# Two-layer modulated transformer: attention, MLP, S5 state-space mixing and GLU

A Trainium2 kernel in Tile, and a series of changes to it. Each change is traced through the code, then its result is given.

The activations stay in SBUF as three `x` tiles of 384 columns each, and weights stream in by DMA into rotating tiles whose tags have a fixed number of slots. `mm3` builds a product from high and low float32r parts with three matmuls that accumulate in one PSUM bank; ScalarE and VectorE evacuate the results and, together with GpSimd, normalise and combine them. Long jobs are written as generators, so that `mod_bank` (the modulation vectors) and `s5_prep` (the state-space tables stored in DRAM) are emitted in steps between other work. Dependencies between the writers and readers of each tile order the engines, and a tile waits for a free slot of its tag at its first write. The two PSUM banks of tag "st" are shared by all the small jobs.

## The inputs

The reference program's inputs, by name, type and shape:

~~~text
x_prompt: float32 [1, 128, 1024]
x_sample: float32 [1, 1024, 1024]
cache_k: float32 [1, 1, 128, 4, 64]
cache_v: float32 [1, 1, 128, 4, 64]
state_ssm: float32 [1, 1, 2, 2, 64, 64]
c: float32 [1, 1024]
c_ctx: float32 [1024]
norm1_g: float32 [2, 1024]
norm2_g: float32 [2, 1024]
w_mod: float32 [2, 1024, 6144]
b_mod: float32 [2, 6144]
w_qkv: float32 [1, 1024, 1536]
w_o: float32 [1, 1024, 1024]
attn_sink: float32 [1, 16]
ssm_lam_re: float32 [1, 2, 64, 64]
ssm_lam_im: float32 [1, 2, 64, 64]
ssm_log_dt: float32 [1, 2, 64]
ssm_b_re: float32 [1, 2, 64, 64, 16]
ssm_b_im: float32 [1, 2, 64, 64, 16]
ssm_c_re: float32 [1, 2, 64, 16, 64]
ssm_c_im: float32 [1, 2, 64, 16, 64]
ssm_d: float32 [1, 1024]
glu_w_a: float32 [1, 1024, 1024]
glu_w_b: float32 [1, 1024, 1024]
mlp_w1: float32 [2, 1024, 4096]
mlp_w2: float32 [2, 4096, 1024]
final_norm_g: float32 [1024]
~~~

## The kernel

This version passes the check below. Parts that the changes do not touch are left out, as marked.

~~~python
import math
from contextlib import ExitStack
from itertools import chain
import numpy as np
import concourse.bass as bass
import concourse.tile as tile
from concourse import mybir
F32 = mybir.dt.float32
F32R = mybir.dt.float32r
BF16 = mybir.dt.bfloat16
AF = mybir.ActivationFunctionType
ALU = mybir.AluOpType
AX = mybir.AxisListType
PSUM = bass.MemoryType.PSUM
DRAM = bass.MemoryType.DRAM
I32 = mybir.dt.int32
D = 1024
KT = 8
NCH = 3
CW = 384
HD = 64
DFF = 4096
EPS = 1e-6
NEG = -1e30
SCALE = 0.125
YS = [range(7), (), (0,2,4,6), (1,3,5), range(1, 8), (1,3,5,7), (2,4,6)]
class Body:
    def __init__(self, tc, a, o, ctx, stop=None):
        self.tc, self.nc, self.a, self.o, self.ctx, self.stop = tc, tc.nc, a, o, ctx, stop
    def pieces(self, c):
        return [(0, CW, 0)] if c < 2 else [(0, 256, 0), (256, CW, 1)]
    def mm3(self, out, lh, ll, rh, rl, first, last):
        mm = self.nc.tensor.matmul
        mm(out, lh, rh, start=first, stop=False)
        mm(out, lh, rl, start=False, stop=False)
        mm(out, ll, rh, start=False, stop=last)
    def split(self, h, l, src, ceng, seng):
        (ceng.copy if ceng is self.nc.scalar else ceng.tensor_copy)(h, src)
        seng.tensor_tensor(out=l, in0=src, in1=h, op=ALU.subtract)
    def consts(self):
        nc, a = self.nc, self.a
        p = self.ctx.enter_context(self.tc.tile_pool(name="consts", bufs=1))
        self.cp = p
        self.R = self.ctx.enter_context(self.tc.tile_pool(name="rot", bufs=2))
        self.N = self.ctx.enter_context(self.tc.tile_pool(name="norm", bufs=3))
        self.H = self.ctx.enter_context(self.tc.tile_pool(name="hbuf", bufs=1))
        self.st = self.ctx.enter_context(self.tc.tile_pool(name="stps", bufs=2, space=PSUM))
        self.rb = {}
        self.x = [p.tile([128, KT, CW], F32, name=f"x{c}") for c in range(NCH)]
        self.csil = p.tile([128, KT, 32], F32, name="csil")
        cin = p.tile([128, KT, 2], F32, name="cin")
        nc.sync.dma_start(cin, a["cc"])
        self.prm = p.tile([128, 3, 64], F32, name="prm")
        self.s0 = p.tile([128, 2, 64], F32, name="s0")
        self.ones = p.tile([128, 1], F32, name="ones")
        nc.vector.memset(self.ones, 1.0)
        nc.vector.memset(self.csil, 0.0)
        sg = p.tile([128, KT, 2], F32, name="sg")
        nc.scalar.activation(sg, cin, AF.Sigmoid)
        nc.vector.tensor_tensor(out=self.csil[:, :, 0:2], in0=cin, in1=sg, op=ALU.mult)
        self.ident = p.tile([128, 128], F32, name="ident")
        self.bmod = p.tile([128, 2, 48], F32, name="bmod")
        self.gn = p.tile([128, 5, KT], F32, name="gn")
        self.zs = p.tile([128, 64, 3], F32, name="zs")
        self.fin = p.tile([128, 2, 64], F32, name="fin")
        self.eye = p.tile([128, 16], F32, name="eye")
        self.dcol = p.tile([128, 32], F32, name="dcol")
        self.dram = self.ctx.enter_context(self.tc.tile_pool(name="scratch", bufs=1, space=DRAM))
        self.mod = [p.tile([128, 48, 2], F32, name=f"mod{i}") for i in range(2)]
        self.gs = [[p.tile([128, KT, 2], F32, name=f"gs{i}{j}") for j in range(2)] for i in range(2)]
    def small_loads(self):
        nc, a = self.nc, self.a
        for t, n in ((self.ident, "ident"), (self.gn, "gn"), (self.bmod, "bmod"),
                     (self.eye, "eye16"), (self.dcol, "ssm_d"), (self.prm, "ssm_lam"), (self.s0, "ssm_s0")):
            nc.sync.dma_start(t, a[n])
    def tt(self, name, dt=F32):
        return self.N.tile([128, CW], dt, name=name, tag="tt", bufs=3)
    def bank(self, name):
        return self.st.tile([128, 512], F32, name=name, tag="st", bufs=2)
    F0, F1 = 2, 3
    LOW = 0
    LA = 2
    PACT = 1
    ST1 = 1
    CC = 1
    SA = 16
    LU = 1
    HU = 0
    HT = 100
    YQ = 0
    HZ = 0
    YD = 1
    UD = 4
    SC = 4
    ND = 2
    HK = 4000
    HM = 4000
    ST2 = 7
    def wload(self, src, cols, kind, ceng=None, seng=None):
        nc = self.nc
        raw = self.R.tile([128, cols], F32, name="wr", tag="wr", bufs=2)
        nc.sync.dma_start(raw, src)
        w = self.R.tile([128, 2, cols], F32R, name=kind, tag=kind, bufs=2)
        self.split(w[:, 0, :], w[:, 1, :], raw, ceng or nc.scalar, seng or nc.vector)
        return w
    def two_tiles(self, pool, name):
        return pool.tile([128, 2, 2, CW], F32R, name=name, tag="ot", bufs=4)
    def mod_bank(self, layer, b, pool, tag, bufs, ng, sbpool, sbtag, burst=KT):
        nc = self.nc
        sb = sbpool.tile([128, 512], F32, name="modsb", tag=sbtag)
        for k0 in range(0, KT, burst):
            ps = self.bank("modps")
            for kt in range(k0, k0 + burst):
                ws = []
                for g2 in range(4 // ng):
                    w = pool.tile([128, ng, 512], F32, name="wm", tag=tag, bufs=bufs)
                    nc.sync.dma_start(w, self.a["w_mod"][layer, b, kt, :, ng * g2:ng * g2 + ng])
                    ws.append(w)
                with self.tc.high_priority(offset=self.HM):
                    for g2 in reversed(range(4 // ng)):
                        for g in range(ng):
                            r = 32 * (ng * g2 + g)
                            nc.tensor.matmul(ps[r:r + 32, :], self.csil[:, kt, :], ws[g2][:, g, :],
                                             start=kt == k0, stop=kt == k0 + burst - 1)
                if kt < k0 + burst - 1:
                    yield
            if k0 == 0:
                nc.scalar.copy(sb, ps)
            else:
                nc.vector.tensor_tensor(out=sb, in0=sb, in1=ps, op=ALU.add)
            yield
        pt = self.bank("modpt")
        for q in range(4):
            nc.tensor.transpose(pt[:, 128 * q:128 * q + 128], sb[:, 128 * q:128 * q + 128], self.ident)
        src = pt.rearrange("p (q g r) -> p g q r", q=4, g=4)[:, :, :, 0:2]
        m = self.mod[layer]
        bm = self.bmod[:, layer, 16 * b:16 * b + 16].rearrange("p (g q) -> p g q", q=4)
        nc.vector.tensor_tensor(out=m[:, 16 * b:16 * b + 16, :].rearrange("p (g q) s -> p g q s", q=4),
                                in0=src, in1=bm[:, :, :, None].to_broadcast([128, 4, 4, 2]), op=ALU.add)
        if b == 0:
            self.make_gs(layer, 0)
        if b == 2:
            self.make_gs(layer, 1)
        yield
    def make_gs(self, layer, j):
        nc = self.nc
        sc = self.mod[layer][:, 24 * j + 8:24 * j + 16, :]
        g = self.gn[:, 2 * j + layer, :]
        nc.vector.scalar_tensor_tensor(out=self.gs[layer][j], in0=sc, scalar=1.0,
                                       in1=g[:, :, None].to_broadcast([128, KT, 2]),
                                       op0=ALU.add, op1=ALU.mult)
    def shift(self, layer, j, kt, s):
        return self.mod[layer][:, 24 * j + kt, s:s + 1]
    def gate(self, layer, j, kt, s):
        return self.mod[layer][:, 24 * j + 16 + kt, s:s + 1]
    def norm_stats(self, c, step=2):
        nc = self.nc
        x = self.x[c]
        rb = self.N.tile([128, CW], F32, name="rb", tag="rb", bufs=3)
        self.rb[c] = rb
        acc = self.N.tile([128, CW], F32, name="nacc", tag="nacc", bufs=1)
        for kt in range(KT):
# ... lines 163 to 169 left out
            if kt % step == step - 1:
                yield
        ps = self.bank("nps")
        for z in (acc, sq):
            for j in range(3):
                nc.tensor.matmul(ps[:, j:j + 1], z[:, 128 * j:128 * j + 128], self.ones,
                                 start=z is acc and j == 0, stop=z is sq, skip_group_check=True)
        st = self.N.tile([128, 4, 3], F32, name="nst", tag="nst", bufs=2)
        v, s, r, t = (st[:, i, :] for i in range(4))
# ... lines 179 to 183 left out
        nc.vector.scalar_tensor_tensor(out=r, in0=t, scalar=1.5, in1=r, op0=ALU.add, op1=ALU.mult)
        pb = self.bank("nrb")
        for j in range(3):
            nc.tensor.transpose(pb[:, 128 * j:128 * j + 128], r[:, j:j + 1].to_broadcast([128, 128]), self.ident)
        nc.scalar.copy(rb, pb[:, 0:CW])
        yield
    def norm_apply(self, c, layer, j, h):
        nc = self.nc
        for kt in range(KT):
            t = self.tt("nt")
            for lo, hi, s in self.pieces(c):
                sh = self.shift(layer, j, kt, s)
                nc.vector.scalar_tensor_tensor(out=t[:, lo:hi], in0=self.x[c][:, kt, lo:hi],
                                               scalar=self.gs[layer][j][:, kt, s:s + 1],
                                               in1=self.rb[c][:, lo:hi], op0=ALU.mult, op1=ALU.mult)
                nc.scalar.activation(h[kt][0][:, lo:hi], t[:, lo:hi], AF.Identity, bias=sh)
                nc.vector.scalar_tensor_tensor(out=h[kt][1][:, lo:hi], in0=t[:, lo:hi], scalar=sh,
                                               in1=h[kt][0][:, lo:hi], op0=ALU.add, op1=ALU.subtract)
            yield
    def h_big(self, pool, name, tag=None):
        t = pool.tile([128, 2, KT, CW], F32R, name=name, tag=tag or name)
        return [(t[:, 0, kt, :], t[:, 1, kt, :]) for kt in range(KT)]
    def h_small(self, name):
        h = []
        for i in range(4):
            t = self.two_tiles(self.R, name)
            h += [(t[:, k, 0, :], t[:, k, 1, :]) for k in range(2)]
        return h
    def rope(self, src, tab):
        nc, A = self.nc, self.A
        t1 = self.tt("rt1")
        nc.gpsimd.tensor_tensor(out=t1, in0=src, in1=tab[:, 0, :], op=ALU.mult)
        t2 = self.tt("rt2")
        nc.vector.stream_shuffle(t2, src, [(i + 16) % 32 for i in range(32)])
        nc.vector.tensor_tensor(out=t2, in0=t2, in1=tab[:, 1, :], op=ALU.mult)
        nc.vector.tensor_tensor(out=src, in0=t1, in1=t2, op=ALU.add)
    def rope_tab(self, c):
        tab = self.A.tile([128, 2, CW], F32, name="rtab", tag="rtab", bufs=1)
        self.nc.sync.dma_start(tab, self.a["rope"][c])
        return tab
    def put_k(self, m, kf, col, n):
        nc, K2 = self.nc, self.K2
        hh = self.tt("khh", F32R)
        nc.scalar.copy(hh[:, :n], kf[:, :n])
        for e in range(2):
            r = slice(64 * e, 64 * e + 64)
            nc.vector.tensor_copy(K2[0:64, 2 * m + e, col:col + n], hh[r, :n])
            nc.vector.tensor_tensor(out=K2[64:128, 2 * m + e, col:col + n], in0=kf[r, :n], in1=hh[r, :n],
                                    op=ALU.subtract)
    def k_part(self, c, m, h, wk, tab, pspool):
        nc = self.nc
        ps = pspool.tile([128, 512], F32, name="kps", tag="acc")
        for kt in range(KT):
            sl = slice(256 * kt + 128 * m, 256 * kt + 128 * m + 128)
            self.mm3(ps[:, 0:CW], wk[0][:, sl], wk[1][:, sl], h[kt][0], h[kt][1], kt == 0, kt == KT - 1)
        kf = self.A.tile([128, CW], F32, name="kf", tag="qf", bufs=2)
        nc.scalar.copy(kf, ps[:, 0:CW])
        if c == 2:
            nc.sync.dma_start(self.o["k"][m], kf[:, 256:384])
        self.rope(kf, tab)
        self.put_k(m, kf, CW * c, CW)
    def v_part(self, c, j, h, wv, pspool):
        nc = self.nc
        ps = pspool.tile([128, 512], F32, name="vps", tag="acc")
        ts = slice(128 * j, 128 * j + 128)
        for kt in range(KT):
            sl = slice(256 * kt, 256 * kt + 256)
            self.mm3(ps[:, 0:256], h[kt][0][:, ts], h[kt][1][:, ts], wv[0][:, sl], wv[1][:, sl],
                     kt == 0, kt == KT - 1)
        blk = 3 * c + j
        nc.scalar.copy(self.V[:, blk], ps[:, 0:256])
        if blk == 8:
            nc.sync.dma_start(self.o["v"], self.V[:, blk])
    def q_load(self, t):
        return self.wload(self.a["w_qo"][t], 1024, "wq")
    def q_put(self, ps, tab):
        nc = self.nc
        qf = self.A.tile([128, CW], F32, name="qf", tag="qf", bufs=2)
        nc.scalar.copy(qf, ps[:, 0:CW])
        self.rope(qf, tab)
        q = self.A.tile([128, 2, 2, CW], F32R, name="q2", tag="q2", bufs=2)
        for e in range(2):
            r, s = slice(64 * e, 64 * e + 64), slice(64 - 64 * e, 128 - 64 * e)
            nc.scalar.copy(q[r, e, 0, :], qf[r, :])
            nc.vector.tensor_tensor(out=q[r, e, 1, :], in0=qf[r, :], in1=q[r, e, 0, :], op=ALU.subtract)
            nc.sync.dma_start(q[s, e, :, :].bitcast(F32), q[r, e, :, :].bitcast(F32))
        return q
    def keys(self, n):
        if n == 8:
            return [8]
        return [b for b in (n - 1, n, n + 1) if 0 <= b <= 7] + [9]
    def s_mm(self, t, n, q):
# ... lines 276 to 280 left out
        st = B.tile([128, 5, 2], F32, name="sst", tag="sst", bufs=8)
        mx, ng, sm, es, rc = (st[:, i, :] for i in range(5))
        sps = []
        for e in range(2):
            ps = self.aps.tile([128, 512], F32, name="sps", tag="s", bufs=3)
# ... lines 286 to 315 left out
    def s_exp(self, s):
        nc = self.nc
        sps, st, nk = s
        mx, ng, sm, es, rc = (st[:, i, :] for i in range(5))
        p = self.B.tile([128, 2, 512], F32, name="pt", tag="pt", bufs=self.LA + 1)
        for e in range(2):
            nc.scalar.activation(p[:, e, :nk], sps[e][:, :nk], AF.Exp, scale=SCALE, bias=ng[:, e:e + 1],
                                 accum_out=sm[:, e:e + 1])
        nc.scalar.activation(es, es, AF.Exp)
        return p, st, nk
    def s_norm(self, s):
        nc = self.nc
        p, st, nk = s
        mx, ng, sm, es, rc = (st[:, i, :] for i in range(5))
        nc.vector.tensor_tensor(out=sm, in0=sm, in1=es, op=ALU.add)
        nc.vector.reciprocal(rc, sm)
        for e in range(2):
            nc.gpsimd.tensor_scalar(p[:, e, :nk], p[:, e, :nk], rc[:, e:e + 1], 1.0, op0=ALU.mult, op1=ALU.mult)
        return p
    def pt_mm(self, n, p):
# ... lines 336 to 338 left out
        for g in range(0, len(kb), 2):
            w = min(2, len(kb) - g)
            ps = self.aps.tile([128, 2, 2, 128], F32, name="tps", tag="tp", bufs=2)
# ... lines 342 to 344 left out
            t = self.B.tile([128, 2, 2, 128], F32, name="ptp", tag="ptp", bufs=3)
# ... lines 346 to 351 left out
    def pv(self, t, n, pts, oh, ol):
        nc = self.nc
        kb = self.keys(n)
        kv = t // 2
        j = n % 3
        ps = self.aps.tile([128, 512], F32, name="pvps", tag="pv", bufs=1)
        for i, b in enumerate(kb):
            for e in range(2):
                nc.tensor.matmul(ps[64 * e:64 * e + 64, 0:128], self.V[:, b, 64 * kv:64 * kv + 64],
                                 pts[i // 2][:, i % 2, e], start=i == 0, stop=i == len(kb) - 1)
        cs = slice(128 * j, 128 * j + 128)
        self.split(oh[:, cs], ol[:, cs], ps[:, 0:128], nc.scalar, nc.vector)
    def q_items(self, t, h, out):
        w = self.q_load(t)
        ps = self.bank("qps")
        out.append(ps)
        for kt in range(KT):
            sl = slice(128 * kt, 128 * kt + 128)
            self.mm3(ps[:, 0:CW], w[:, 0, sl], w[:, 1, sl], h[kt][0], h[kt][1], kt == 0, kt == KT - 1)
            yield
    def wo_items(self, c, half, ot):
        def load(m):
            return self.wload(self.a["w_qo"][8 + m][:, 512 * half:512 * half + 512], 512, "wo")
        w = load(0)
        for m in range(KT):
# ... lines 377 to 386 left out
            yield
    def add_x(self, c, m, ps, layer, j):
        nc = self.nc
        for lo, hi, s in self.pieces(c):
            nc.vector.scalar_tensor_tensor(out=self.x[c][:, m, lo:hi], in0=ps[:, lo:hi],
                                           scalar=self.gate(layer, j, m, s), in1=self.x[c][:, m, lo:hi],
                                           op0=ALU.mult, op1=ALU.add)
    def w_kv(self, k, w):
        nc = self.nc
        for q in range(2):
            raw = self.R.tile([128, 1024], F32, name="wr", tag="wr", bufs=2)
            sl = slice(1024 * q, 1024 * q + 1024)
            nc.sync.dma_start(raw, self.a["w_kv"][k][:, sl])
            self.split(w[0][:, sl], w[1][:, sl], raw, nc.scalar, nc.vector if k == 0 and q == 0 else nc.gpsimd)
    def attention(self):
        nc, tc, a = self.nc, self.tc, self.a
        with ExitStack() as ctx:
            A = ctx.enter_context(tc.tile_pool(name="attn", bufs=1, reuse_waits="tile"))
            self.A = A
            self.K2 = A.tile([128, 4, 1280], F32R, name="K2")
            self.V = A.tile([128, 10, 256], F32, name="V")
            self.mask = A.tile([128, 2, 128], BF16, name="mask")
            self.identb = A.tile([128, 128], BF16, name="identb")
            self.sink = A.tile([128, 16], F32, name="sink")
            self.nsink = A.tile([128, 16], F32, name="nsink")
            Q = {}
            with ExitStack() as c2:
                P = c2.enter_context(tc.tile_pool(name="pro", bufs=1, reuse_waits="tile"))
                ps = c2.enter_context(tc.tile_pool(name="props", bufs=6, space=PSUM))
                wv = [P.tile([128, 2048], F32R, name=f"wv{i}") for i in range(2)]
# ... lines 417 to 421 left out
                mk = P.tile([128, 2, 128], F32, name="mkf")
                kc = P.tile([128, 2, 128], F32, name="kc")
# ... lines 424 to 456 left out
            B = ctx.enter_context(tc.tile_pool(name="att2", bufs=2, reuse_waits="tile"))
            self.B = B
            self.aps = ctx.enter_context(tc.tile_pool(name="attps", bufs=2, space=PSUM))
# ... lines 460 to 462 left out
            NU = len(units)
            S = {}
# ... lines 465 to 467 left out
            def drain(g, n=None):
                if g is None:
                    return
                for i, _ in enumerate(g):
                    if n is not None and i == n - 1:
                        return
            def q_start(tau):
                out = []
                qgen[tau] = (self.q_items(tau % 8, h[tau // 8], out), out)
            def q_step(tau, n):
                drain(qgen[tau][0], n)
            def q_done(tau):
                drain(qgen[tau][0])
                Q[tau] = self.q_put(qgen[tau][1][0], tabs[tau // 8])
            def s_start(i):
                c, t, jj = units[i]
                S[i] = self.s_mm(t, 3 * c + jj, Q[8 * c + t])
            LA = self.LA
# ... lines 486 to 489 left out
            def modfill():
                for b in (1, 2):
                    yield from self.mod_bank(0, b, self.R, "wo", 2, 2, B, "modsb", 2)
            def pace(r, n, total):
                return (r + 1) * total // n - r * total // n
# ... lines 495 to 553 left out
    def mlp(self, layer, bg=None):
        nc, tc, a = self.nc, self.tc, self.a
        with ExitStack() as ctx:
            M = ctx.enter_context(tc.tile_pool(name=f"mlp{layer}", bufs=1, reuse_waits="tile"))
            self.M = M
            ps = ctx.enter_context(tc.tile_pool(name=f"mlpps{layer}", bufs=6, space=PSUM))
# ... lines 560 to 570 left out
            def load(name, pool, tag, src):
                w = [pool.tile([128, 2048], F32R, name=name, tag=tag, bufs=2) for _ in range(2)]
                for q in range(2):
                    sl = slice(1024 * q, 1024 * q + 1024)
                    raw = self.R.tile([128, 1024], F32, name="wr", tag="wr", bufs=2)
                    nc.sync.dma_start(raw, src[:, sl])
                    self.split(w[0][:, sl], w[1][:, sl], raw, nc.scalar, nc.vector)
                return w
# ... lines 579 to 581 left out
            def fill(where):
                with self.tc.high_priority(offset=-self.LOW):
                    for _ in range((self.F0, self.F1)[where]):
                        next(gen, None)
            for fb in range(nb):
                w2 = load("w2", M, "w2", a["w2"][layer, fb])
                acts = []
                for c in range(NCH):
                    at = self.two_tiles(self.R, "at")
                    acts.append(at)
                    for m in range(2):
                        pt = ps.tile([128, 512], F32, name="m1", tag="acc")
# ... lines 594 to 604 left out
                for c in range(NCH):
                    stats = self.norm_stats(c, 1) if fb == nb - 1 else iter(())
                    for m in range(KT):
                        pt = ps.tile([128, 512], F32, name="m2", tag="acc")
# ... lines 609 to 623 left out
            for _ in gen:
                pass
    def cmul(self, eng, o_r, o_i, ar, ai, br, bi, t, neg=False):
        eng.tensor_tensor(out=o_r, in0=ar, in1=br, op=ALU.mult)
        eng.tensor_tensor(out=t, in0=ai, in1=bi, op=ALU.mult)
        eng.tensor_tensor(out=o_r, in0=o_r, in1=t, op=ALU.subtract)
        eng.tensor_tensor(out=o_i, in0=ar, in1=bi, op=ALU.mult)
        eng.tensor_tensor(out=t, in0=ai, in1=br, op=ALU.mult)
        if neg:
            self.nc.vector.scalar_tensor_tensor(out=o_i, in0=o_i, scalar=-1.0, in1=t, op0=ALU.mult,
                                                op1=ALU.subtract)
        else:
            eng.tensor_tensor(out=o_i, in0=o_i, in1=t, op=ALU.add)
# ... lines 637 to 650 left out
    def reduce(self, x, t, q=1):
        v = self.nc.vector
        mg = 12582912.0
        v.tensor_scalar(t, x, q / (2 * math.pi), mg, op0=ALU.mult, op1=ALU.add)
        v.tensor_scalar(t, t, mg, None, op0=ALU.subtract)
        for k in (self.C1, self.C2, 2 * math.pi - self.C1 - self.C2):
            v.scalar_tensor_tensor(out=x, in0=t, scalar=-k / q, in1=x, op0=ALU.mult, op1=ALU.add)
# ... lines 658 to 683 left out
    NPA = 92
    NT = 147
    NF, NE = 21, 7
    def s5_consts(self, pa, qs):
        nc, a = self.nc, self.a
        v = nc.vector
        G = self.GQ
        w2 = self.M.tile([128, 4, 8, G], F32, name="w2", tag="pt")
        w3 = self.M.tile([128, 2, 8, G], F32, name="w3", tag="bt")
        an, tt, zz, nn = (w2[:, i] for i in range(4))
        sn, cs = (w3[:, i] for i in range(2))
        ww = self.M.tile([128, 30, G], F32, name="ww", tag="d")
# ... lines 696 to 707 left out
        t, q = an[:, 0:8, :], w2[:, 1:3, 0:8, :]
        yield
        v.memset(pr[:, 0, :], 1.0)
        v.memset(pi[:, 0, :], 0.0)
# ... lines 712 to 734 left out
        v.tensor_tensor(out=fi, in0=fi, in1=rd, op=ALU.mult)
        yield
        lo, hi = slice(0, 64), slice(64, 128)
        fe = lambda o, n: pa[:, :, o:o + n].rearrange("p g j -> p j g")
        F_r, F_i, E_r, E_i = fe(34, 21), fe(55, 21), fe(76, 7), fe(83, 7)
        nc.scalar.copy(pa[:, :, 90], fr)
        nc.scalar.copy(pa[:, :, 91], fi)
        for k, z in ((0, pr), (1, pi)):
            pg, pb = fe(9 * k, 9), fe(18 + 8 * k, 8)
            nc.scalar.copy(pg[lo], z[lo])
            nc.scalar.copy(pg[hi], z[hi, 8::-1, :])
            nc.scalar.copy(pb[lo], z[lo, 0:8, :])
            nc.scalar.copy(pb[hi], z[hi, 7::-1, :])
        f0, e0 = 10, 3
        for z, o in ((F_r, f0), (E_r, e0)):
# ... lines 750 to 768 left out
        for z_r, z_i, n in ((F_r, F_i, f0), (E_r, E_i, e0)):
            nc.scalar.copy(z_r[:, 0:n, :], z_r[:, 2 * n:n:-1, :])
            nc.scalar.mul(z_i[:, 0:n, :], z_i[:, 2 * n:n:-1, :], -1.0)
        zs = self.zs[:, qs]
# ... lines 773 to 792 left out
        v.tensor_tensor(out=zi, in0=zi, in1=t1, op=ALU.subtract)
        yield
    GB = 4
    GQ = 16
    GP = 2
    def s5_prep(self):
        nc, a, GB, NT = self.nc, self.a, self.GP, self.NT
        v, gp = nc.vector, nc.gpsimd
        self.bt_d = self.dram.tile([128, 64, 384], F32, name="bt_d")
        self.ex_d = self.dram.tile([128, 64, 2, 128], F32, name="ex_d")
        self.dt_d = self.dram.tile([128, 64, 2, NT], F32, name="dt_d")
        lo, hi = slice(0, 64), slice(64, 128)
        M = self.M
        pq = self.R.tile([128, self.GQ, self.NPA], F32, name="pq", tag="ot", bufs=4)
        for b in range(64 // GB):
            gs = slice(GB * b, GB * b + GB)
            i = GB * b % self.GQ
            if i == 0:
                yield from self.s5_consts(pq, slice(GB * b, GB * b + self.GQ))
            pa = pq[:, i:i + GB]
            bc = M.tile([128, GB, 4, 16], F32, name="bc", tag="bc")
            nc.sync.dma_start(bc, a["ssm_bc"][:, gs])
            bb = M.tile([128, 2, GB, 16], F32, name="bb", tag="bb")
            bz = M.tile([128, 2, 2, GB + 1, 16], F32, name="bz", tag="bz")
            t0 = M.tile([128, GB, 16], F32, name="t0", tag="t0")
# ... lines 818 to 821 left out
            for d, r in ((0, lo), (1, hi)):
                nc.scalar.copy(bz[r, d, :, 0:GB, :], bb[r])
            yield
            g = M.tile([128, GB, 2, 9, 16], F32, name="g", tag="g")
            sh = [128, GB, 9, 16]
            t = M.tile(sh, F32, name="t", tag="pt")
            p_r, p_i = (pa[:, :, 9 * k:9 * k + 9][:, :, :, None].to_broadcast(sh) for k in range(2))
            c_r, c_i = (bc[:, :, 2 + k, :][:, :, None, :].to_broadcast(sh) for k in range(2))
            self.cmul(v, g[:, :, 0], g[:, :, 1], p_r, p_i, c_r, c_i, t, neg=True)
            yield
            sh = [128, GB, 16, 8]
            bm = self.R.tile([128, 2, GB, 16, 8], F32, name="bm", tag="wo", bufs=2)
            for k in range(2):
                t = M.tile(sh, F32, name="t", tag="pp")
                x0, x1 = (pa[:, :, 18 + 8 * j:26 + 8 * j][:, :, None, :].to_broadcast(sh) for j in range(2))
                y0, y1 = (bb[:, j][:, :, :, None].to_broadcast(sh) for j in ((0, 1) if k == 0 else (1, 0)))
                gp.tensor_tensor(out=bm[:, k], in0=x0, in1=y0, op=ALU.mult)
                gp.tensor_tensor(out=t, in0=x1, in1=y1, op=ALU.mult)
                gp.tensor_tensor(out=bm[:, k], in0=bm[:, k], in1=t, op=ALU.subtract if k == 0 else ALU.add)
            yield
            d = M.tile([128, GB, 2, NT], F32, name="d", tag="d")
            sh = [128, GB, self.NE, self.NF]
            e = [pa[:, :, 76 + 7 * k:83 + 7 * k][:, :, :, None].to_broadcast(sh) for k in range(2)]
            f = [pa[:, :, 34 + 21 * k:55 + 21 * k][:, :, None, :].to_broadcast(sh) for k in range(2)]
            for k in range(2):
                t = M.tile(sh, F32, name="t", tag="pt")
# ... lines 848 to 850 left out
                v.tensor_tensor(out=o, in0=o, in1=t, op=ALU.subtract if k == 0 else ALU.add)
            nc.sync.dma_start(self.dt_d[:, gs], d)
            yield
            kp = self.bank("kp")
            with self.tc.high_priority(offset=self.HK):
                for k in (1, 0):
                    for d in range(2):
                        for q in range(GB):
                            r = 64 * d + 32 * q
                            nc.tensor.matmul(kp[r:r + 32, 0:128],
                                             bz[:, d, k].rearrange("p g c -> p (g c)")[:, 16 * q:16 * q + 32],
                                             g[:, q, k, d:d + 8, :].rearrange("p j c -> p (j c)"),
                                             start=k == 1, stop=k == 0)
            ks = M.tile([64, 256], F32, name="ks", tag="pp")
            nc.scalar.copy(ks[:, 112:240], kp[lo, 0:128])
            nc.scalar.copy(ks[:, 0:112], kp[hi, 0:112])
            nc.scalar.copy(ks[:, 240:256], kp[hi, 112:128])
            v.scalar_tensor_tensor(out=ks[:, 112:128], in0=self.eye[0:64], scalar=self.dcol[0:64, b:b + 1],
                                   in1=ks[:, 112:128], op0=ALU.mult, op1=ALU.add)
            v.tensor_tensor(out=ks[:, 112:128], in0=ks[:, 112:128], in1=ks[:, 240:256], op=ALU.add)
            for q in range(GB):
                w = ks[32 * q:32 * q + 16, 0:128]
                nc.sync.dma_start(self.bt_d[:, GB * b + q, 256:384],
                                  bass.AP(tensor=w.tensor, offset=w.offset, ap=[list(w.ap[0]), [16, 8], [1, 128]]))
            nc.sync.dma_start(self.ex_d[lo, gs], g[lo, :, :, 1:9, :])
            nc.sync.dma_start(self.ex_d[hi, gs], g[hi, :, :, 0:8, :])
            yield
            bt = M.tile([128, GB, 2, 128], F32, name="bt", tag="bt")
            tp = self.bank("bmt")
            for q in range(GB):
                for k in range(2):
                    nc.tensor.transpose(tp[:, 256 * q + 128 * k:256 * q + 128 * k + 128],
                                        bm[:, k, q].rearrange("p c s -> p (c s)"), self.ident)
            nc.scalar.copy(bt.rearrange("p g k m -> p (g k m)"), tp[:, 0:256 * GB])
            nc.sync.dma_start(self.bt_d[:, gs, 0:256], bt.rearrange("p g k m -> p g (k m)"))
            yield
    def s5(self):
        if isinstance(self.YD, int):
            self.YD = YS[self.YD]; self.UD = YS[self.UD]
        nc, tc, a, GB, ND, NT = self.nc, self.tc, self.a, self.GB, self.NT, self.NT - 1
        v, gp, act = nc.vector, nc.gpsimd, nc.scalar
        mm = nc.tensor.matmul
        u_d = self.dram.tile([8, 128, 8, 145], F32, name="u_d")
        y_d = self.dram.tile([8, 128, 8, 145], F32, name="y_d")
        ctx = ExitStack()
        Y = ctx.enter_context(tc.tile_pool(name="ypool", bufs=1, reuse_waits="tile"))
        yh = self.H.tile([128, 5, 1152], F32, name="yh", tag="h")
        yy = Y.tile([128, 3, 1152], F32, name="yy")
# ... lines 899 to 902 left out
        with ExitStack() as c2:
            S = c2.enter_context(tc.tile_pool(name="s5", bufs=1, reuse_waits="tile"))
            ps = c2.enter_context(tc.tile_pool(name="s5ps", bufs=2, space=PSUM))
            am = S.tile([128, NT + 2], F32, name="am")
# ... lines 907 to 911 left out
            def load_u(kt):
                hs = self.R.tile([128, 8, 145], F32, name="hs", tag="wq", bufs=2)
                act.mul(hs[:, :, 128:129], self.ident[:, 0:8][:, :, None], 0.0)
                for c in range(NCH):
                    t = self.tt("nt")
                    (gp if kt else v).tensor_tensor(out=t, in0=self.x[c][:, kt, :], in1=self.rb[c], op=ALU.mult)
                    for l, h, s in self.pieces(c):
                        k0 = 48 * c if s == 0 else 129
                        n = (h - l) // 8
                        act.activation(hs[:, ::-1, k0:k0 + n].rearrange("p s k -> p k s"),
                                       t[:, l:h].rearrange("p (k s) -> p k s", s=8), AF.Identity,
                                       scale=self.gs[1][0][:, kt, s:s + 1], bias=self.shift(1, 0, kt, s))
                u = S.tile([128, 8, 145], F32, name="u8", tag="u8", bufs=2)
                if kt in self.UD:
# ... lines 926 to 931 left out
            def load_t(b):
                gsl = slice(GB * b, GB * b + GB)
                bt = self.R.tile([128, GB, 384], F32, name="bt", tag="ot", bufs=4)
                nc.sync.dma_start(bt, self.bt_d[:, gsl])
                D = self.R.tile([128, GB, 2, ND], F32, name="D", tag="ot", bufs=4) if b % 2 == 0 else \
                    S.tile([128, GB, 2, ND], F32, name="D", tag="D", bufs=2)
                nc.sync.dma_start(D, self.dt_d[:, gsl])
                ex = self.R.tile([128, GB, 2, 128], F32, name="ex", tag=("wo", "wr")[b % 2], bufs=2)
                nc.sync.dma_start(ex, self.ex_d[:, gsl])
                return bt, D, ex
            def v_mm(b, u, bt):
                V = ps.tile([128, 2, 2, 512], F32, name="V", tag="v", bufs=1)
                for q in range(GB):
                    for k in range(2):
                        o = 145 * (q % 2)
                        for r in range(2):
                            x = u[:, GB * (b % 2) + q, :]
                            mm(V[64 * r:64 * r + 64, k, q // 2, o:o + 145],
                               bt[:, q, 128 * k + 64 * r:128 * k + 64 * r + 64], x[:, ::-1] if r else x,
                               start=q % 2 == 0, stop=q % 2 == 1, skip_group_check=True)
                return V
            def scan(b, V, D):
                gsl = slice(GB * b, GB * b + GB)
                at = S.tile([128, GB, NT], F32, name="at", tag="at", bufs=2)
                for q in range(GB):
                    act.activation(at[:, q, :], am[:, 0:NT], AF.Copy, scale=self.zs[:, GB * b + q, 2:3])
                W = S.tile([128, 2, GB, NT], F32, name="W", tag="W", bufs=1)
                zin = self.zs[:, gsl, 0:2].rearrange("p g k -> p k g")
                act.copy(W[lo, :, :, 0], zin[lo])
                gp.memset(W[hi, :, :, 0:1], 0.0)
                t = S.tile([128, 2, GB, 145], F32, name="t", tag="t", bufs=1)
# ... lines 963 to 973 left out
                Zs = S.tile([128, 2, GB, NT], F32, name="Zs", tag="Zs", bufs=1)
# ... lines 975 to 977 left out
                Z = S.tile([128, 2, GB, NT], F32, name="Z", tag="Z", bufs=1)
                with self.tc.high_priority(offset=self.HZ):
                    act.copy(Z[hi, :, :, 0:145], Zs[hi, :, :, 144::-1])
                    act.copy(Z[lo], Zs[lo])
                gp.memset(Z[hi, :, :, 145:146], 0.0)
                return Z
            def states(b, Z, D):
                gsl = slice(GB * b, GB * b + GB)
                PA = S.tile([128, 2, GB, NT], F32, name="PA", tag="PA", bufs=1)
                PB = S.tile([128, 2, GB, NT], F32, name="PB", tag="PB", bufs=1)
# ... lines 988 to 995 left out
            def t_mm(b, u, bt):
                out = []
                for g in range(0, GB, 2):
                    yp = ps.tile([128, 512], F32, name="yp", tag="y", bufs=2) if b % 2 == 0 else self.bank("yp")
                    out.append(yp)
                    for q in (g, g + 1):
                        mm(yp[:, 145 * (q - g):145 * (q - g) + 145], bt[:, q, 256:384], u[:, GB * (b % 2) + q, :],
                           start=q == g, stop=False, skip_group_check=True)
                return out
            def y_mm(b, yps, ex, PA, PB, y8):
                for g, yp in zip(range(0, GB, 2), yps):
                    for q in (g, g + 1):
                        o = yp[:, 145 * (q - g):145 * (q - g) + 145]
                        for k in range(2):
                            for P in (PA, PB):
                                mm(o, ex[:, q, k, :], P[:, k, q, 0:145], start=False, stop=k == 1 and P is PB,
                                   skip_group_check=True)
                    gq = GB * (b % 2) + g
                    act.copy(y8[:, gq:gq + 2, :], yp[:, 0:290].rearrange("p (g k) -> p g k", k=145))
            def out_y(kt, y8):
                yt = S.tile([128, 8, 145], F32, name="yt", tag="yt", bufs=1)
# ... lines 1017 to 1031 left out
            for b in range(nb + 1):
                if b < nb:
                    if b == 0:
                        us[1] = load_u(1)
                    if b % 2 == self.LU and (b + self.LU) // 2 + 1 < KT and b:
                        with self.tc.high_priority(offset=self.HU):
                            us[(b + self.LU) // 2 + 1] = load_u((b + self.LU) // 2 + 1)
                    if b + 1 < nb:
                        with self.tc.high_priority(offset=self.HT):
                            tb[b + 1] = load_t(b + 1)
                    Zs[b] = scan(b, Vs.pop(b), tb[b][1])
# ... lines 1043 to 1045 left out
                if b > 0:
                    c = b - 1
                    if c % 2 == 0:
                        y8 = S.tile([128, 8, 145], F32, name="y8", tag="y8", bufs=1)
# ... lines 1050 to 1054 left out
    def glu_w(self, k, m):
        nc = self.nc
        raw = self.R.tile([128, 1024], F32, name="wr", tag="wr", bufs=2)
        nc.sync.dma_start(raw, self.a["glu"][k, m])
        w = self.R.tile([128, 2, 1024], F32R, name="gw", tag="wq", bufs=2) if m % 2 == 0 else \
            self.Gp.tile([128, 2, 1024], F32R, name="gw", tag="gw", bufs=2)
        self.split(w[:, 0, :], w[:, 1, :], raw, nc.scalar, nc.vector)
        return w
    def glu(self):
        nc, tc, a = self.nc, self.tc, self.a
        with ExitStack() as ctx:
            self.Gp = Gp = ctx.enter_context(tc.tile_pool(name="glu", bufs=1, reuse_waits="tile"))
            ps = ctx.enter_context(tc.tile_pool(name="glups", bufs=3, space=PSUM))
            hb = self.h_big(Gp, "yb")
            for c in range(NCH):
# ... lines 1070 to 1072 left out
                if c == 2:
                    self.mh = {0: self.h_big(self.H, "h")}
                    fill = chain(self.norm_apply(0, 1, 1, self.mh[0]), self.norm_stats(1))
                for m in range(KT):
                    pt = []
                    for k in range(2):
                        w = self.glu_w(k, m) if c or m else self.gw0[k]
                        p = ps.tile([128, 512], F32, name="gp", tag="acc", bufs=6)
                        pt.append(p)
                        for kt in range(KT):
                            sl = slice(128 * kt, 128 * kt + 128)
# ... lines 1084 to 1088 left out
                    self.add_x(c, m, sg, 1, 0)
                    if c == 2 and m > 0:
                        for _ in range(2):
                            next(fill, None)
                if c == 0:
                    nc.sync.dma_start(self.o["st"], self.fin)
# ... lines 1095 to 1099 left out
    def final(self, c):
        nc = self.nc
        for k in range(0, KT, 2):
            o = self.R.tile([128, 2, CW], F32, name="fo", tag=("wo", "wq")[k // 2 % 2] if c < 2 else "ot",
                            bufs=2 if c < 2 else 4)
            for kt in (k, k + 1):
                x, g, z = self.x[c][:, kt, :], self.gn[:, 4, kt:kt + 1], o[:, kt - k, :]
                if c < 2 or k == 6:
                    nc.scalar.activation(z, x, AF.Copy, scale=g)
                    nc.gpsimd.tensor_tensor(out=z, in0=z, in1=self.rb[c], op=ALU.mult)
# ... lines 1110 to 1112 left out
            nc.sync.dma_start(self.o["y"][c, :, k:k + 2], o)
            yield
    def background(self):
        for b in range(3):
            yield from self.mod_bank(1, b, self.R, "wo", 2, 2, self.M, "g", 2)
        yield from self.s5_prep()
    def dump_x(self):
        for c in range(NCH):
            self.nc.sync.dma_start(self.o["y"][c], self.x[c])
    def start(self):
        nc, a = self.nc, self.a
        with ExitStack() as ctx:
            W = ctx.enter_context(self.tc.tile_pool(name="start", bufs=1, reuse_waits="tile"))
            g = self.mod_bank(0, 0, W, "wm", 3, 4, self.R, "wo")
            for _ in range(self.ST1):
                next(g)
            nc.sync.dma_start(self.x[1], a["x"][1])
            self.small_loads()
            for _ in self.norm_stats(1):
                pass
            for _ in range(self.ST2):
                next(g, None)
            self.wk = [self.R.tile([128, 2048], F32R, name="wk", tag="wq", bufs=2) for _ in range(2)]
            self.w_kv(0, self.wk)
# ... lines 1137 to 1139 left out
    def run(self):
# ... lines 1141 to 1150 left out
        else:
            for c in (0, 2):
                self.nc.sync.dma_start(self.x[c], self.a["x"][c])
            with ExitStack() as ctx:
                self.M = ctx.enter_context(self.tc.tile_pool(name="tm", bufs=1))
# ... lines 1156 to 1162 left out
def host_consts():
    c = {}
    c["ident"] = np.eye(128, dtype=np.float32)
    c["eye16"] = np.tile(np.eye(32, 16, dtype=np.float32), (4, 1))
    am = np.ones((128, 148), np.float32)
# ... lines 1168 to 1190 left out
    t = np.stack([np.tile(cos, (2, 1)), np.tile(sin, (2, 1))], 1)
    c["rope"] = np.ascontiguousarray(t.reshape(128, 2, 3, 384).transpose(2, 0, 1, 3))
    return c
def host_layout(i):
# ... lines 1195 to 1201 left out
    r["bmod"] = i["b_mod"].reshape(2, 48, 128).transpose(2, 0, 1)
    r["w_mod"] = i["w_mod"].reshape(2, 8, 128, 3, 4, 512).transpose(0, 3, 1, 2, 4, 5)
    wq = i["w_qkv"][0]
    r["w_kv"] = wq[:, 1024:].reshape(8, 128, 2, 256).transpose(2, 1, 0, 3).reshape(2, 128, 2048)
# ... lines 1206 to 1223 left out
    r["ssm_d"] = np.tile(np.concatenate([d, d], -1).transpose(1, 2, 0).reshape(64, 32), (2, 1))
    r.update(host_consts())
    return {k: np.ascontiguousarray(v) for k, v in r.items()}
_OUTS = {"y": (3, 128, 8, 384), "k": (2, 128, 128), "v": (128, 256), "st": (128, 2, 64)}
def build(tc, a, o, stop=None):
    with ExitStack() as ctx:
        pass
        Body(tc, a, o, ctx, stop).run()
def kernel(**inputs):
# ... lines 1233 to 1236 left out
    a = {k: nc.dram_tensor(f"in_{k}_dram", v.shape, mybir.dt.from_np(v.dtype), kind="ExternalInput").ap()
         for k, v in arrays.items()}
    o = {k: nc.dram_tensor(f"out_{k}_dram", s, F32, kind="ExternalOutput").ap() for k, s in _OUTS.items()}
# ... lines 1240 to 1249 left out
~~~

## The check

Each version is built for the chip and then run in the instruction-level simulator with its race detector on. The run must end, and the outputs must be finite and agree with the reference within bounds. A version can fail by a data race (a PSUM bank conflict among them), a semaphore race, a deadlock, NaN or inf, wrong values, a read of memory that it has not written, or a refusal by the build. The simulator fills memory that was never written with NaN and refuses most reads of bytes that still belong to an earlier tile. Tile gives a tile its slot at its first write; tiles of one tag take their slots in the order in which the code first writes them, while other ready work may be reordered; a deadlock over slots is found when the kernel is built.

## Change 1, to the kernel above

~~~diff
--- before.py
+++ after.py
@@ -33,7 +33,7 @@
         mm = self.nc.tensor.matmul
         mm(out, lh, rh, start=first, stop=False)
         mm(out, lh, rl, start=False, stop=False)
-        mm(out, ll, rh, start=False, stop=last)
+        self.mm = mm(out, ll, rh, start=False, stop=last)
     def split(self, h, l, src, ceng, seng):
         (ceng.copy if ceng is self.nc.scalar else ceng.tensor_copy)(h, src)
         seng.tensor_tensor(out=l, in0=src, in1=h, op=ALU.subtract)
@@ -105,30 +105,41 @@
         return w
     def two_tiles(self, pool, name):
         return pool.tile([128, 2, 2, CW], F32R, name=name, tag="ot", bufs=4)
-    def mod_bank(self, layer, b, pool, tag, bufs, ng, sbpool, sbtag, burst=KT):
-        nc = self.nc
-        sb = sbpool.tile([128, 512], F32, name="modsb", tag=sbtag)
+    def mod_bank(self, layer, b, pool, tag, bufs, ng, sbpool, sbtag, burst=KT, ahead=False):
+        nc = self.nc
+        sb = None
+        def load(kt):
+            ws = []
+            for g2 in range(4 // ng):
+                w = pool.tile([128, ng, 512], F32, name="wm", tag=tag, bufs=bufs)
+                nc.sync.dma_start(w, self.a["w_mod"][layer, b, kt, :, ng * g2:ng * g2 + ng])
+                ws.append(w)
+            return ws
+        if ahead:
+            ws = load(0)
+            yield
         for k0 in range(0, KT, burst):
             ps = self.bank("modps")
             for kt in range(k0, k0 + burst):
-                ws = []
-                for g2 in range(4 // ng):
-                    w = pool.tile([128, ng, 512], F32, name="wm", tag=tag, bufs=bufs)
-                    nc.sync.dma_start(w, self.a["w_mod"][layer, b, kt, :, ng * g2:ng * g2 + ng])
-                    ws.append(w)
+                if not ahead:
+                    ws = load(kt)
                 with self.tc.high_priority(offset=self.HM):
                     for g2 in reversed(range(4 // ng)):
                         for g in range(ng):
                             r = 32 * (ng * g2 + g)
                             nc.tensor.matmul(ps[r:r + 32, :], self.csil[:, kt, :], ws[g2][:, g, :],
                                              start=kt == k0, stop=kt == k0 + burst - 1)
+                if ahead and kt < KT - 1:
+                    ws = load(kt + 1)
                 if kt < k0 + burst - 1:
                     yield
             if k0 == 0:
+                sb = sbpool.tile([128, 512], F32, name="modsb", tag=sbtag)
                 nc.scalar.copy(sb, ps)
             else:
                 nc.vector.tensor_tensor(out=sb, in0=sb, in1=ps, op=ALU.add)
-            yield
+            if burst < KT or not ahead:
+                yield
         pt = self.bank("modpt")
         for q in range(4):
             nc.tensor.transpose(pt[:, 128 * q:128 * q + 128], sb[:, 128 * q:128 * q + 128], self.ident)
@@ -795,7 +806,7 @@
     GB = 4
     GQ = 16
     GP = 2
-    def s5_prep(self):
+    def s5_prep(self, mods):
         nc, a, GB, NT = self.nc, self.a, self.GP, self.NT
         v, gp = nc.vector, nc.gpsimd
         self.bt_d = self.dram.tile([128, 64, 384], F32, name="bt_d")
@@ -830,7 +841,7 @@
             self.cmul(v, g[:, :, 0], g[:, :, 1], p_r, p_i, c_r, c_i, t, neg=True)
             yield
             sh = [128, GB, 16, 8]
-            bm = self.R.tile([128, 2, GB, 16, 8], F32, name="bm", tag="wo", bufs=2)
+            bm = M.tile([128, 2, GB, 16, 8], F32, name="bm", tag="bt")
             for k in range(2):
                 t = M.tile(sh, F32, name="t", tag="pp")
                 x0, x1 = (pa[:, :, 18 + 8 * j:26 + 8 * j][:, :, None, :].to_broadcast(sh) for j in range(2))
@@ -851,8 +862,17 @@
                 v.tensor_tensor(out=o, in0=o, in1=t, op=ALU.subtract if k == 0 else ALU.add)
             nc.sync.dma_start(self.dt_d[:, gs], d)
             yield
+            bt = M.tile([128, GB, 2, 128], F32, name="bt", tag="bt")
+            tp = self.bank("bmt")
+            for q in range(GB):
+                for k in range(2):
+                    nc.tensor.transpose(tp[:, 256 * q + 128 * k:256 * q + 128 * k + 128],
+                                        bm[:, k, q].rearrange("p c s -> p (c s)"), self.ident)
+            nc.scalar.copy(bt.rearrange("p g k m -> p (g k m)"), tp[:, 0:256 * GB])
+            nc.sync.dma_start(self.bt_d[:, gs, 0:256], bt.rearrange("p g k m -> p g (k m)"))
+            yield
             kp = self.bank("kp")
-            with self.tc.high_priority(offset=self.HK):
+            with self.tc.issue_after(self.mm.ins), self.tc.high_priority(offset=self.HK):
                 for k in (1, 0):
                     for d in range(2):
                         for q in range(GB):
@@ -874,15 +894,7 @@
                                   bass.AP(tensor=w.tensor, offset=w.offset, ap=[list(w.ap[0]), [16, 8], [1, 128]]))
             nc.sync.dma_start(self.ex_d[lo, gs], g[lo, :, :, 1:9, :])
             nc.sync.dma_start(self.ex_d[hi, gs], g[hi, :, :, 0:8, :])
-            yield
-            bt = M.tile([128, GB, 2, 128], F32, name="bt", tag="bt")
-            tp = self.bank("bmt")
-            for q in range(GB):
-                for k in range(2):
-                    nc.tensor.transpose(tp[:, 256 * q + 128 * k:256 * q + 128 * k + 128],
-                                        bm[:, k, q].rearrange("p c s -> p (c s)"), self.ident)
-            nc.scalar.copy(bt.rearrange("p g k m -> p (g k m)"), tp[:, 0:256 * GB])
-            nc.sync.dma_start(self.bt_d[:, gs, 0:256], bt.rearrange("p g k m -> p g (k m)"))
+            next(mods, None)
             yield
     def s5(self):
         if isinstance(self.YD, int):
@@ -1113,9 +1125,10 @@
             nc.sync.dma_start(self.o["y"][c, :, k:k + 2], o)
             yield
     def background(self):
-        for b in range(3):
-            yield from self.mod_bank(1, b, self.R, "wo", 2, 2, self.M, "g", 2)
-        yield from self.s5_prep()
+        mods = chain(*(self.mod_bank(1, b, self.R, "wo", 2, 2, self.M, "g", KT, True) for b in range(3)))
+        yield from self.s5_prep(mods)
+        for _ in mods:
+            yield
     def dump_x(self):
         for c in range(NCH):
             self.nc.sync.dma_start(self.o["y"][c], self.x[c])
~~~

The change prefetches the `wm` tiles in `mod_bank`, steps layer 1's banks from inside `s5_prep`, moves `bm` to tag "bt", puts the `bt` transposes before `kp`, and orders the `kp` matmuls after `self.mm`. Two things are to be checked: whether the "st" banks suffice while `modps` is held across yields, and whether `w3`, `bm` and `bt` can take the single "bt" slot in turn.

`bank` serves tag "st" with `bufs=2`. Under `ahead` one `mod_bank` yields nine times: after `load(0)`, after `kt` 0 to 6, and at its end. `modps` keeps one bank across seven of these yields. The other bank passes from `bmt` to `kp`; each is emptied by `nc.scalar.copy`, which needs no further bank. `modpt` is written after `nc.scalar.copy(sb, ps)`, which ends `modps`. The Trainium skill's page "PSUM — Partial Sum Buffer" limits a starting matmul's clearing to its own bank, so `modps` keeps its sum.

In tag "bt", `s5_consts` runs to its end before `bm` is written, which ends `w3`. Four transposes read `bm` into `tp`, and the copy into `bt` needs all four. One DMA reads `bt`, and the slot is free for the next batch.

Prefetched `wm` tiles hold both "wo" slots between steps, but `s5_prep` claims none, and `load(kt + 1)` matches the next matmuls. `sb` takes tag "g" after the `ex_d` DMAs and ends in the same step. `self.mm` stands before the `kp` matmuls in the code, so the added edge agrees with the code order.

Verdict: it passes the check.

Result: the version passed the check.

## Change 2, on top of change 1

~~~diff
--- before.py
+++ after.py
@@ -841,7 +841,7 @@
             self.cmul(v, g[:, :, 0], g[:, :, 1], p_r, p_i, c_r, c_i, t, neg=True)
             yield
             sh = [128, GB, 16, 8]
-            bm = M.tile([128, 2, GB, 16, 8], F32, name="bm", tag="bt")
+            bm = self.R.tile([128, 2, GB, 16, 8], F32, name="bm", tag="wo", bufs=2)
             for k in range(2):
                 t = M.tile(sh, F32, name="t", tag="pp")
                 x0, x1 = (pa[:, :, 18 + 8 * j:26 + 8 * j][:, :, None, :].to_broadcast(sh) for j in range(2))
~~~

The change allocates `bm` in `s5_prep` from pool `self.R` under tag "wo" with two buffers, in place of tag "bt" of `M`. Two things are to be checked: whether `bm` can obtain a "wo" slot while prefetched `wm` tiles await their matmuls, and whether those matmuls can get their `modps` bank independently of `bmt`, which reads `bm`.

Tag "wo" of `self.R` has `bufs=2`. At the end of the first batch, `next(mods, None)` runs `load(0)` of the first bank, which fills 4 // 2 = 2 `wm` tiles and yields. Both slots are taken. Their only readers, the `kt` 0 matmuls, are emitted at the end of the second batch. Before them the second batch writes its own `bm` with `gp.tensor_tensor(out=bm[:, k], in0=x0, in1=y0, op=ALU.mult)`, and that write waits until a `wm` tile has been read.

The `kt` 0 matmuls write `modps`, a tile of tag "st". In code order the second batch first writes `bmt`, then `kp`, then `modps`, so `modps` cannot take a bank ahead of `bmt`. The first write of `bmt` is a transpose that reads `bm`. The high priority on the matmuls does not alter the order of first writes within a tag.

The circle is closed: two `wm` tiles hold two of two "wo" slots until the matmuls into `modps`; `modps` stands behind `bmt`; `bmt` needs `bm`; `bm` needs a "wo" slot.

Verdict: it deadlocks.

Result: the version deadlocked.

~~~text
DeadlockException: Deadlock detected!
Tile bz_7796 (needed by I-7804, InstMemset from kernel.py::832) is waiting for a slot of tag 'bz' (without tag= or offset=, a tile's tag is its name) of pool 'mlp0' (bufs=1); all of that tag's slots are held by bz_7576.
Tile bm_7595 (needed by I-7597, InstTensorTensor from kernel.py::849) is waiting for a slot of tag 'wo' of pool 'rot' (bufs=2); all of that tag's slots are held by wm_7505, wm_7507.
Tile t_7600 (needed by I-7602, InstTensorTensor from kernel.py::850) is waiting for a slot of tag 'pp' of pool 'mlp0' (bufs=1); all of that tag's slots are held by t_7596.
Tile bc_8065 (needed by I-8066, InstDMACopy from kernel.py::825) is waiting for a slot of tag 'bc' (without tag= or offset=, a tile's tag is its name) of pool 'mlp0' (bufs=1); all of that tag's slots are held by bc_7793.
[cut]
~~~

## Change 3, on top of change 1

~~~diff
--- before.py
+++ after.py
@@ -129,8 +129,6 @@
                             r = 32 * (ng * g2 + g)
                             nc.tensor.matmul(ps[r:r + 32, :], self.csil[:, kt, :], ws[g2][:, g, :],
                                              start=kt == k0, stop=kt == k0 + burst - 1)
-                if ahead and kt < KT - 1:
-                    ws = load(kt + 1)
                 if kt < k0 + burst - 1:
                     yield
             if k0 == 0:
~~~

The change removes from `mod_bank` the load of the next `kt`'s weights that followed each group of matmuls under `ahead`. Two things are to be checked: whether `ws[g2]` holds the `w_mod` slices that belong to the `kt` of `self.csil[:, kt, :]` in every matmul, and whether the `wm` tiles keep their "wo" slots until their last read.

`background` passes `True` for `ahead`, so `if not ahead:` skips `ws = load(kt)`, and the one remaining call for these banks is `load(0)` before the loop. The loop still takes `self.csil[:, kt, :]` for `kt` 0 to 7, while `ws[g2]` stays bound to the slices of `w_mod[1, b, 0]`. One of the eight products has its own weights; the other seven multiply `csil` slices 1 to 7 by weight slice 0.

The two `wm` tiles hold both "wo" slots from `load(0)` to the `kt` 7 matmuls, their last readers. `s5_prep` claims no "wo" slot, since `bm` has tag "bt", and the next bank's `load(0)` comes later in the code. Every read therefore finds written, live bytes.

The sum in `modps` is finite but wrong. It goes through `sb` and `modpt` into `self.mod[1]` and, by `make_gs`, into `self.gs[1]`. `load_u` and `add_x(c, m, sg, 1, 0)` use these, so the S5 state and `y` come out wrong. Layer 0's banks leave `ahead` false and still load each `kt`.

Verdict: it gives wrong values.

Result: the version gave wrong values.

~~~text
output 0 (1, 128, 1024): relative error 9.831e-01 (under 2e-2 is asked for); farthest at (0, 66, 972): -778.1405029296875 for 939.0113525390625
output 1 (1, 1024, 1024): relative error 9.700e-01 (under 2e-2 is asked for); farthest at (0, 8, 171): -1092.929443359375 for 459.6513977050781
output 2 (1, 1, 128, 4, 64): relative error 4.728e-07 (under 2e-2 is asked for); farthest at (0, 0, 43, 0, 22): -13.8723726272583 for -13.872392654418945
output 3 (1, 1, 128, 4, 64): relative error 4.747e-07 (under 2e-2 is asked for); farthest at (0, 0, 12, 2, 12): -18.58286476135254 for -18.582883834838867
output 4 (1, 1, 2, 2, 64, 64): relative error 4.317e-01 (under 2e-2 is asked for); farthest at (0, 0, 0, 1, 23, 5): -0.031090114265680313 for 0.45679518580436707
~~~

## Change 4, on top of change 1

~~~diff
--- before.py
+++ after.py
@@ -33,7 +33,7 @@
         mm = self.nc.tensor.matmul
         mm(out, lh, rh, start=first, stop=False)
         mm(out, lh, rl, start=False, stop=False)
-        self.mm = mm(out, ll, rh, start=False, stop=last)
+        mm(out, ll, rh, start=False, stop=last)
     def split(self, h, l, src, ceng, seng):
         (ceng.copy if ceng is self.nc.scalar else ceng.tensor_copy)(h, src)
         seng.tensor_tensor(out=l, in0=src, in1=h, op=ALU.subtract)
@@ -121,8 +121,11 @@
         for k0 in range(0, KT, burst):
             ps = self.bank("modps")
             for kt in range(k0, k0 + burst):
-                if not ahead:
-                    ws = load(kt)
+                ws = []
+                for g2 in range(4 // ng):
+                    w = pool.tile([128, ng, 512], F32, name="wm", tag=tag, bufs=bufs)
+                    nc.sync.dma_start(w, self.a["w_mod"][layer, b, kt, :, ng * g2:ng * g2 + ng])
+                    ws.append(w)
                 with self.tc.high_priority(offset=self.HM):
                     for g2 in reversed(range(4 // ng)):
                         for g in range(ng):
@@ -862,17 +865,8 @@
                 v.tensor_tensor(out=o, in0=o, in1=t, op=ALU.subtract if k == 0 else ALU.add)
             nc.sync.dma_start(self.dt_d[:, gs], d)
             yield
-            bt = M.tile([128, GB, 2, 128], F32, name="bt", tag="bt")
-            tp = self.bank("bmt")
-            for q in range(GB):
-                for k in range(2):
-                    nc.tensor.transpose(tp[:, 256 * q + 128 * k:256 * q + 128 * k + 128],
-                                        bm[:, k, q].rearrange("p c s -> p (c s)"), self.ident)
-            nc.scalar.copy(bt.rearrange("p g k m -> p (g k m)"), tp[:, 0:256 * GB])
-            nc.sync.dma_start(self.bt_d[:, gs, 0:256], bt.rearrange("p g k m -> p g (k m)"))
-            yield
             kp = self.bank("kp")
-            with self.tc.issue_after(self.mm.ins), self.tc.high_priority(offset=self.HK):
+            with self.tc.high_priority(offset=self.HK):
                 for k in (1, 0):
                     for d in range(2):
                         for q in range(GB):
@@ -894,6 +888,15 @@
                                   bass.AP(tensor=w.tensor, offset=w.offset, ap=[list(w.ap[0]), [16, 8], [1, 128]]))
             nc.sync.dma_start(self.ex_d[lo, gs], g[lo, :, :, 1:9, :])
             nc.sync.dma_start(self.ex_d[hi, gs], g[hi, :, :, 0:8, :])
+            yield
+            bt = M.tile([128, GB, 2, 128], F32, name="bt", tag="bt")
+            tp = self.bank("bmt")
+            for q in range(GB):
+                for k in range(2):
+                    nc.tensor.transpose(tp[:, 256 * q + 128 * k:256 * q + 128 * k + 128],
+                                        bm[:, k, q].rearrange("p c s -> p (c s)"), self.ident)
+            nc.scalar.copy(bt.rearrange("p g k m -> p (g k m)"), tp[:, 0:256 * GB])
+            nc.sync.dma_start(self.bt_d[:, gs, 0:256], bt.rearrange("p g k m -> p g (k m)"))
             next(mods, None)
             yield
     def s5(self):
~~~

The change loads `wm` inside the `kt` loop of `mod_bank` regardless of `ahead`, keeps the `load` calls under `ahead`, moves the `bt` transposes after `kp`, and drops `issue_after` and `self.mm`. Two things are to be checked: whether every `wm` tile written by `load` gives back its "wo" slot, and whether `bm` is fully read before `bt` takes the "bt" slot.

Under `ahead` a bank calls `load` eight times, for 16 `wm` tiles, but each trip of the `kt` loop starts with `ws = []` and loads two tiles for its own `kt`. The matmuls read only these, so weights and `self.csil[:, kt, :]` agree. A tile from `load` has one accessor, the DMA that fills it. A slot is released once all accessors of its tile are done, so an unread tile gives its "wo" slot back when that DMA ends. The 16 tiles that are read meet their matmuls in the step that loads them, so none waits for a later batch.

`bm` is written by `gp` into tag "bt". Between that and its transposes stand `d`, `kp` and `ks`, none of them in that tag. The copy into `bt` reads `tp`, which needs all four transposes, so `bm` is fully read before `bt` is first written.

`issue_after` was the only user of `self.mm` and carried no data; the `kp` matmuls still depend on the writers of `bz` and `g`.

Verdict: it passes the check.

Result: the version passed the check.

## Change 5, on top of change 1

~~~diff
--- before.py
+++ after.py
@@ -33,7 +33,7 @@
         mm = self.nc.tensor.matmul
         mm(out, lh, rh, start=first, stop=False)
         mm(out, lh, rl, start=False, stop=False)
-        self.mm = mm(out, ll, rh, start=False, stop=last)
+        mm(out, ll, rh, start=False, stop=last)
     def split(self, h, l, src, ceng, seng):
         (ceng.copy if ceng is self.nc.scalar else ceng.tensor_copy)(h, src)
         seng.tensor_tensor(out=l, in0=src, in1=h, op=ALU.subtract)
@@ -806,7 +806,7 @@
     GB = 4
     GQ = 16
     GP = 2
-    def s5_prep(self, mods):
+    def s5_prep(self):
         nc, a, GB, NT = self.nc, self.a, self.GP, self.NT
         v, gp = nc.vector, nc.gpsimd
         self.bt_d = self.dram.tile([128, 64, 384], F32, name="bt_d")
@@ -862,17 +862,8 @@
                 v.tensor_tensor(out=o, in0=o, in1=t, op=ALU.subtract if k == 0 else ALU.add)
             nc.sync.dma_start(self.dt_d[:, gs], d)
             yield
-            bt = M.tile([128, GB, 2, 128], F32, name="bt", tag="bt")
-            tp = self.bank("bmt")
-            for q in range(GB):
-                for k in range(2):
-                    nc.tensor.transpose(tp[:, 256 * q + 128 * k:256 * q + 128 * k + 128],
-                                        bm[:, k, q].rearrange("p c s -> p (c s)"), self.ident)
-            nc.scalar.copy(bt.rearrange("p g k m -> p (g k m)"), tp[:, 0:256 * GB])
-            nc.sync.dma_start(self.bt_d[:, gs, 0:256], bt.rearrange("p g k m -> p g (k m)"))
-            yield
             kp = self.bank("kp")
-            with self.tc.issue_after(self.mm.ins), self.tc.high_priority(offset=self.HK):
+            with self.tc.high_priority(offset=self.HK):
                 for k in (1, 0):
                     for d in range(2):
                         for q in range(GB):
@@ -894,7 +885,15 @@
                                   bass.AP(tensor=w.tensor, offset=w.offset, ap=[list(w.ap[0]), [16, 8], [1, 128]]))
             nc.sync.dma_start(self.ex_d[lo, gs], g[lo, :, :, 1:9, :])
             nc.sync.dma_start(self.ex_d[hi, gs], g[hi, :, :, 0:8, :])
-            next(mods, None)
+            yield
+            bt = M.tile([128, GB, 2, 128], F32, name="bt", tag="bt")
+            tp = self.bank("bmt")
+            for q in range(GB):
+                for k in range(2):
+                    nc.tensor.transpose(tp[:, 256 * q + 128 * k:256 * q + 128 * k + 128],
+                                        bm[:, k, q].rearrange("p c s -> p (c s)"), self.ident)
+            nc.scalar.copy(bt.rearrange("p g k m -> p (g k m)"), tp[:, 0:256 * GB])
+            nc.sync.dma_start(self.bt_d[:, gs, 0:256], bt.rearrange("p g k m -> p g (k m)"))
             yield
     def s5(self):
         if isinstance(self.YD, int):
@@ -1125,10 +1124,9 @@
             nc.sync.dma_start(self.o["y"][c, :, k:k + 2], o)
             yield
     def background(self):
-        mods = chain(*(self.mod_bank(1, b, self.R, "wo", 2, 2, self.M, "g", KT, True) for b in range(3)))
-        yield from self.s5_prep(mods)
-        for _ in mods:
-            yield
+        for b in range(3):
+            yield from self.mod_bank(1, b, self.R, "wo", 2, 2, self.M, "g", 2)
+        yield from self.s5_prep()
     def dump_x(self):
         for c in range(NCH):
             self.nc.sync.dma_start(self.o["y"][c], self.x[c])
~~~

The change restores the `bt` transposes after `kp`, drops `issue_after` and `self.mm`, and runs layer 1's `mod_bank` calls before `s5_prep` with burst 2, while `bm` stays under tag "bt". Two things are to be checked: whether `w3`, `bm` and `bt` can succeed one another in the "bt" slot, and whether `sb`, allocated in the first burst, collects every later burst's partial sum.

`w3` is local to `s5_consts`, which `yield from` runs to its end before the batch writes `bm`. `bm` is then read by four transposes, now placed after `kp`; `d`, `kp` and `ks` in between do not use tag "bt". The copy into `bt` reads `tp`, the output of those four transposes, so it follows the last read of `bm`. One DMA to `self.bt_d[:, gs, 0:256]` reads `bt` and frees the slot for the next batch.

With burst 2, `k0` takes 0, 2, 4 and 6. At 0 the generator binds `sb` and copies `ps` into it; the local name survives each yield, so the three later bursts add their `ps` to the same tile. One copy and three adds cover all eight `kt`, and the `modpt` transposes depend on the last add.

`sb` holds the "g" slot across yields, but all three banks end before `s5_prep` starts, so no `g` is written meanwhile. `ahead` is false, so `ws = load(kt)` precedes its own matmuls, and the closing yield of each burst is kept.

Verdict: it passes the check.

Result: the version passed the check.
